# A change to a kernel

A Trainium2 kernel in raw Bass. Each change is traced through the code before it is run; then its result is given, and at the end why.

## The inputs

From the reference program:

~~~python
D_MODEL = 1024
BATCH = 1
SEQ = 512
DEPTH = 2
DEC_BATCH = 8
DEC_SEQ = 4
PAST_LEN = 256
PAGE_SIZE = 128
N_MIXERS = 2
N_CONV_LAYERS = (DEPTH + N_MIXERS - 1) // N_MIXERS
N_NSA_LAYERS = DEPTH // N_MIXERS
CONV_WIDTH = 31
N_HEADS = 16
HEAD_DIM = D_MODEL // N_HEADS
KV_GROUPS = 4
GROUP_SIZE = N_HEADS // KV_GROUPS
N_BRANCH = 3
CMP_BLOCK = 32
CMP_STRIDE = 16
CMP_HIDDEN = 2 * HEAD_DIM
SEL_BLOCK = 64
N_SELECT = 16
WINDOW = 512
Q_BLOCK = 64
D_FF = 4 * D_MODEL
PLE_DIM = 256
ROPE_THETA = 10000.0
EPS = 1e-6
Q_COLS = N_HEADS * HEAD_DIM
KV_COLS = 2 * N_BRANCH * KV_GROUPS * HEAD_DIM
GATE_COLS = N_BRANCH * N_HEADS
NSA_IN_COLS = Q_COLS + KV_COLS + GATE_COLS
kernel_name = 'hybrid_conformer_nsa_decode_step'
~~~

The reference program's inputs, by name, type and shape:

~~~text
x_prompt: float32 [1, 512, 1024]
x_sample: float32 [8, 4, 1024]
state_conv: float32 [1, 8, 30, 1024]
cache_k_cmp: float32 [1, 20, 128, 4, 64]
cache_v_cmp: float32 [1, 20, 128, 4, 64]
cache_k_sel: float32 [1, 20, 128, 4, 64]
cache_v_sel: float32 [1, 20, 128, 4, 64]
state_k_win: float32 [1, 8, 256, 4, 64]
state_v_win: float32 [1, 8, 256, 4, 64]
page_table: int32 [8, 2]
p_prompt: float32 [2, 1, 512, 256]
p_sample: float32 [2, 8, 4, 256]
norm_mix_pre: float32 [2, 1024]
norm_mix_post: float32 [2, 1024]
norm_ffn_pre: float32 [2, 1024]
norm_ffn_post: float32 [2, 1024]
conv_w_in: float32 [1, 1024, 2048]
conv_b_in: float32 [1, 2048]
conv_w_dw: float32 [1, 31, 1024]
conv_b_dw: float32 [1, 1024]
conv_ln_g: float32 [1, 1024]
conv_ln_b: float32 [1, 1024]
conv_w_out: float32 [1, 1024, 1024]
conv_b_out: float32 [1, 1024]
nsa_w_in: float32 [1, 1024, 2608]
nsa_b_gate: float32 [1, 48]
nsa_pe_k: float32 [1, 32, 64]
nsa_pe_v: float32 [1, 32, 64]
nsa_wk_c1: float32 [1, 2048, 128]
nsa_wk_c2: float32 [1, 128, 64]
nsa_wv_c1: float32 [1, 2048, 128]
nsa_wv_c2: float32 [1, 128, 64]
nsa_w_o: float32 [1, 1024, 1024]
ffn_w_in: float32 [2, 1024, 4096]
ffn_w_out: float32 [2, 4096, 1024]
ple_w_gate: float32 [2, 1024, 1024]
ple_w_proj: float32 [2, 256, 1024]
~~~

## The kernel

This version passes the check below. Parts that the changes do not touch are left out, as marked.

~~~python
from contextlib import ExitStack
import concourse.bass as bass
from concourse import mybir
F32 = mybir.dt.float32
F32R = mybir.dt.float32r
BF16 = mybir.dt.bfloat16
I32 = mybir.dt.int32
ALU = mybir.AluOpType
ACT = mybir.ActivationFunctionType
AX = mybir.AxisListType
ds = bass.ds
P = 128
D = 1024
NC = D // P
SEQ = 512
DB, DT = 8, 4
NS = DB * DT
T = SEQ + NS
HT = T // 2
NH, HD, KG = 16, 64, 4
GQ = NH // KG
PAST, PAGE = 256, 128
NPAGE = PAST // PAGE
# ... lines 24 to 30 stand in the diff
NSLABCOL = 256
SLAB = NC * NSLABCOL
EPS = 1e-6
SCALE = HD ** -0.5
NEG = -1e30
FLOOR = -1e28
XP = CW - 1 + SEQ
XS = (CW - 1 + DT) * DB
XC = XP + XS
QT = SEQ // P
# ... lines 41 to 43 left out
C_ID, C_ROT, C_COS, C_SIN = 0, 128, 256, 256 + T
# ... lines 45 to 52 left out
C_ONE = C_SEL + 4 * 128
# ... lines 54 to 57 left out
class Link:
    def __init__(self, eng, chain):
        self.eng, self.chain, self.count, self.var, self.per = eng, chain, {}, None, {}
    def loop(self, var, **per):
        self.var, self.per, self.start = var, per, dict(self.count)
    def end(self, trips):
        for s, n in self.count.items():
            p = n - self.start.get(s, 0)
            assert p == self.per.get(s.name, 0), (s.name, p)
            self.count[s] = self.start.get(s, 0) + p * trips
# ... lines 68 to 70 left out
    def last(self):
        return self.count.get(self.chain, 0)
    def __call__(self, ins, s=None, wait=True):
        s = self.chain if s is None else s
        self.count[s] = self.count.get(s, 0) + 1
        ins.then_inc(s, 1)
        if wait:
            n = self.count[s]
            self.eng.wait_ge(s, n if self.var is None else self.var * self.per[s.name] + n)
def trunk(nc, a, o):
    ctx = ExitStack()
    with ctx:
# ... lines 83 to 116 left out
        F = sb("sub_out", [P, NC, T])
# ... lines 118 to 121 left out
        TMP = [sb(f"tmp{i}", [P, T]) for i in range(4)]
        RS = sb("rstd", [P, T])
        QV = sb("inv_var", [P, T])
        CST = sb("consts", [P, C_ALL])
# ... lines 126 to 136 left out
        ID = CST[:, C_ID:C_ID + P]
        ONE = CST[:, C_ONE:C_ONE + P]
        (XTOK, STT, WDT, VROW), e = over(f_at, ("x_tok", [P, NTT, D], F32), ("state_tok", [120, 2, D], F32),
                                         ("wdw_rows", [CW, D], F32), ("vec_rows", [V_ALL, P], F32))
        assert e <= end_at, (e, end_at)
        (XIN, PRD), e = over(h_at, ("conv_in", [P, NC, XC], F32), ("tap_products", [P, 2, NS * CW], F32))
        assert e <= f_at
        (PTOK,), e = over(g_at, ("ple_tok", [P, NTT, PLE], F32))
        (CST_OUT,), e = over(e, ("conv_state_rows", [32, 2, D], F32))
        assert e <= end_at
        TW = P // TURNS
        (WDS, DG, IDT), e = over(g_at, ("w_dw_turned", [P, TURNS - 1, NC, 32], F32), ("tap_diag", [P, 16, TW], F32), ("ident_tile", [P, TW], F32))
# ... lines 149 to 220 left out
        PS = ctx.enter_context(nc.psum_tensor("ps", [P, 8, 512], F32))
# ... lines 222 to 225 left out
        blk_free = sem("blk_free")
# ... lines 227 to 231 left out
        S = {n: sem(n) for n in (
            "ld_const", "ld_id", "x_rows", "xs_lo", "st_full", "st_used", "r_rows", "ld_vec", "ld_state", "ld_p",
            "row_sq", "row_rstd", "r_act", "xs_tmp", "w0_raw",  "ld_wdt", "w0_hi", "w0_lo", "bank_full", "bank_free", "x_scaled", "masks",
            "xs_hi", "xs_full", "y_full", "glu_used", "conv_done",
            "dev_ready", "dev_used", "sq_ready", "sq_sum", "sq_used", "var_ready", "std_ready", "stat_ready", "stat_used", "r_ready", "xh_ready",
            "rsq_ready", "rsq_used", "rsum_ready",
            "hid_sq", "hid_hi", "h_ready", "mean_ready", "silu_ready",
            "diag_ready", "diag_used", "tap_weights", "tap_full", "tap_used", "cs_rows", "y_rows", "ple_full", "ple_lo", "ple_hi",
# ... lines 240 to 262 left out
        def ffn_stages(l):
            out = []
            for q in range(FF // D):
                out.append((cols(a["ffn_w_in"][l, :, q * D:(q + 1) * D]), 4))
                out.append((cols(a["ffn_w_out"][l, q * D:(q + 1) * D, :]), 4))
# ... lines 268 to 280 left out
        B_CONV, B_CONVO, B_FFN0 = 2, 18, 26
# ... lines 282 to 285 left out
        def end_phase(eng, k):
            eng.drain().then_inc(phase, 1)
            eng.wait_ge(phase, 4 * k)
        def split_hi(act, s, par, half, before):
            act.wait_ge(w_raw[par], half * 32 + 32)
            act.wait_ge(blk_full, before)
            act.activation(WH[par][:, :], RAW[par][:, :], ACT.Copy).then_inc(w_hi, 1)
# ... lines 293 to 296 left out
        def blk(par):
            return PS[:, 2 * par:2 * par + 2, 0:HT]
        def two(t):
            return t.rearrange("p (h n) -> p h n", h=2)
# ... lines 301 to 306 left out
        HALVES = (slice(0, HT), slice(HT, T))
        def pe_block(pe, par, bpar, b, s, mb, xh, xl, ready, x0, nk=NC, width=NSLABCOL,
                     mb_step=P):
            pe.wait_ge(blk_free, b - 1)
            if mb == 0:
                pe.wait_ge(w_lo, s + 1)
            for k in range(nk):
                if ready is not None:
                    pe.wait_ge(ready, x0 + k + 1)
                m = three_products(pe, [PS[:, 2 * bpar + h, 0:HT] for h in range(2)], k, k == 0, k == nk - 1,
                                   k * width + mb * mb_step, xh, xl, par, HALVES)
            m.then_inc(blk_full, 1)
        def pe_slab_by_chunk(pe, s, b, xh, xl, ready, x0):
            pe.wait_ge(blk_free, b)
            pe.wait_ge(w_lo, s + 1)
            for k in range(NC):
                pe.wait_ge(ready, x0 + k + 1)
                for mb in range(2):
                    m = three_products(pe, [PS[:, 2 * mb + h, 0:HT] for h in range(2)], k, k == 0, k == NC - 1,
                                       k * NSLABCOL + mb * P, xh, xl, s % 2, HALVES)
                    if k == NC - 1:
                        m.then_inc(blk_full, 1)
        def pe_linear(pe, s0, b0, x0):
            pe_slab_by_chunk(pe, s0, b0, XH, XL, x_ready, x0)
            for j in range(1, 4):
                for mb in range(2):
# ... lines 333 to 342 stand in the diff
            n = TAPS[c]
            for j in range(0, n, TURNS):
                pe.wait_ge(S["diag_ready"], FIRST[c] + j + TURNS)
                for r in range(TURNS):
                    k = j + r
# ... lines 348 to 355 stand in the diff
            for r in range(1, TURNS):
                n = P - r * TW
                sp.dma_start(dst(r)[0:n], x[r * TW:P]).then_inc(done, 16)
                sp.dma_start(dst(r)[n:P], x[0:r * TW]).then_inc(done, 16)
        def diags_act(act, c, first, end):
            for j in range(first, end):
                r = j % TURNS
                act.wait_ge(S["diag_used"], FIRST[c] + j + 1)
                act.activation(DG[:, (FIRST[c] + j) % N_DG, :], IDT[:, :], ACT.Copy,
                               scale=WDS[:, r - 1, c, j:j + 1] if r else WDW[:, c, j:j + 1]).then_inc(S["diag_ready"], 1)
        def act_split_ahead(act, i, s0, b0, h, per=2):
# ... lines 367 to 375 left out
        STAT = PS[:, 4:6, 0:HT]
        def sq_tile(n, c):
            return RS[:, :] if c == 0 else (G[:, c, :] if n == 2 else TMP[c % 2][:, :])
# ... lines 379 to 382 left out
        def sq_dve(dve, L, n, c):
            dve.wait_ge(S["sq_ready"], 8 * n + c + 1)
            L(dve.tensor_tensor(RS[:, :], RS[:, :], sq_tile(n, c), ALU.add), S["sq_sum"])
        def pe_ones(pe, src, first, last):
            for h, c in enumerate(HALVES):
                m = pe.matmul(PS[:, 4 + h, 0:HT], ONE, src[:, c], start=first, stop=last)
            return m
        def sum_pe(pe, n, m):
            pe.wait_ge(S["stat_used"], m)
# ... lines 392 to 398 left out
        def rstd_act(act, L, used):
            L.count[S["stat_used"]] = used - 1
            L(act.activation(two(TMP[3][:, :]), STAT, ACT.Ln, bias=EPS_COL, scale=1.0 / D), S["stat_used"])
            L(act.activation(RS[:, :], TMP[3][:, :], ACT.Exp, scale=-0.5), S["std_ready"], wait=False)
# ... lines 403 to 406 left out
        def residual_dve(dve, L, gpost, gnext, nr, nx):
            def low(c):
# ... lines 409 to 412 left out
                else:
                    L(dve.scalar_tensor_tensor(XL[:, c, :], R[:, c, :], vec(gnext + c), XH[:, c, :].bitcast(F32),
                                               ALU.mult, ALU.subtract), x_ready, wait=False)
            scaled = {}
            for c in range(NC + 2):
                if c < NC:
                    if c >= 2:
                        dve.wait_ge(S["r_ready"], 8 * nr + c - 1)
                    L(dve.scalar_tensor_tensor(TMP[2 + c % 2][:, :], F[:, c, :], vec(gpost + c), RS[:, :], ALU.mult, ALU.mult),
                      wait=False)
                    scaled[c] = L.last()
                if 1 <= c <= NC:
                    L.need(scaled[c - 1])
                    L(dve.tensor_tensor(R[:, c - 1, :], R[:, c - 1, :], TMP[2 + (c - 1) % 2][:, :], ALU.add), S["r_ready"],
# ... lines 427 to 429 left out
        def residual_act(act, L, gnext, nr, nx):
            for c in range(NC):
                act.wait_ge(S["r_ready"], 8 * nr + c + 1)
                scale = {} if gnext is None else {"scale": vec(gnext + c)}
                L(act.activation(XH[:, c, :], R[:, c, :], ACT.Copy, **scale), S["xh_ready"], wait=False)
# ... lines 435 to 438 left out
        def rsq_dve(dve, L, l, c):
            dve.wait_ge(S["rsq_ready"], 8 * l + c + 1)
            L(dve.tensor_tensor(QV[:, :], QV[:, :], RS[:, :], ALU.add), S["rsq_used"])
        def ffn_pe(pe, l, s0, b0, nx, nsq, m):
# ... lines 443 to 455 left out
            for c in range(2):
                for t in range(QT):
                    pe.transpose(PS[:, 6 + c, t * P:(t + 1) * P], PTOK[:, t, c * P:(c + 1) * P], ID)
            for c in range(2):
                m_ = pe.transpose(PS[:, 4, c * NS:(c + 1) * NS], PTOK[0:NS, QT, c * P:(c + 1) * P], ID[0:NS, 0:NS])
# ... lines 461 to 468 left out
            pe.wait_ge(S["stat_used"], m)
# ... lines 470 to 508 left out
        def ffn_act(act, L, l, s0, b0, nx, nr, nsq, nstd, last):
            h0 = 32 * l
            def quarter(q, square=None, squares=False):
                for j in range(8):
# ... lines 513 to 516 left out
                    if j < 4:
                        for mb in range(2):
                            c = 2 * j + mb
                            if c == 0:
                                act.wait_ge(blk_free, q * 16 + b0)
# ... lines 522 to 524 left out
                            act.activation(two(TMP[mb][:, :]), blk(mb), ACT.Relu).then_inc(blk_free, 1)
                            act.wait_ge(S["hid_sq"], q * 8 + (h0 + c + 1))
                            L(act.activation(HH[:, c, :], TMP[2 + mb][:, :], ACT.Copy), S["hid_hi"], wait=False)
# ... lines 528 to 532 left out
            for c in range(2):
                L(act.activation(PH[:, c, 0:SEQ], PS[:, 6 + c, :], ACT.Copy), S["ple_hi"], wait=False)
            L(act.activation(PH[:, :, SEQ:T], PLE_S, ACT.Copy), S["ple_hi"], wait=False)
# ... lines 536 to 543 left out
            def square(c):
                act.wait_ge(blk_free, 48 + b0 + 8 + c + 1)
# ... lines 546 to 552 left out
            def ple(m):
                act.wait_ge(blk_full, b + m + 1)
                act.activation(two(G[:, m, :]), blk(m % 2), ACT.Copy).then_inc(blk_free, 1)
# ... lines 556 to 558 left out
            L(act.activation(RS[:, :], TMP[3][:, :], ACT.Exp, scale=-0.5), S["std_ready"], wait=False)
            ple(1)
            for c in range(NC):
# ... lines 562 to 564 left out
                L(act.activation(XH[:, c, :], R[:, c, :], ACT.Copy), S["xh_ready"], wait=False)
            for j in range(4):
# ... lines 567 to 569 left out
                for mb in range(2):
# ... lines 571 to 573 left out
                    act.activation(two(TMP[mb][:, :]), blk(mb), ACT.Sigmoid).then_inc(blk_free, 1)
# ... lines 575 to 584 left out
        def ffn_dve(dve, L, l, s0, b0, nx, nr, gpost, nsq, nstd, last):
            h0 = 32 * l
            def quarter(q, first=False, sums=False):
                for j in range(8):
# ... lines 589 to 595 left out
                    for mb in range(2):
                        c = 2 * (j % 4) + mb
                        if j < 4:
                            L.count[blk_free] = L.count.get(blk_free, 0) + 1
                            dve.wait_ge(blk_free, q * 16 + (b0 + c + 1))
# ... lines 601 to 626 left out
            L(dve.scalar_tensor_tensor(two(TMP[2][:, :]), STAT, 1.0 / D, two(QV[:, :]), ALU.mult, ALU.add), S["stat_used"], wait=False)
            dve.drain().then_inc(S["var_ready"], 1)
# ... lines 629 to 631 left out
            for j in range(4):
                if not (last and j == 3):
                    split_lo(dve, s + 2 + j, (s + 2 + j) % 2)
                for mb in range(2):
                    c = 2 * j + mb
                    dve.wait_ge(blk_free, b + 8 + c + 1)
# ... lines 638 to 642 left out
        def load_p(pool, l):
            pool.dma_start(PTOK[:, 0:QT, :], a["p_prompt"][l, 0].rearrange("(t p) d -> p t d", p=P)).then_inc(S["ld_p"], 16)
            pool.dma_start(PTOK[0:NS, QT, :], a["p_sample"][l].rearrange("b t d -> (b t) d")).then_inc(S["ld_p"], 16)
        def conv_states(pool):
            pool.dma_start(o["conv_state_s"][0, :, 0:CW - 1 - DT, :], a["state_conv"][0, :, DT:CW - 1, :]).then_inc(stores_pool, 16)
            pool.wait_ge(S["cs_rows"], 4)
            pool.dma_start(o["conv_state_p"][0, 0], CST_OUT[0:CW - 1, 0, :]).then_inc(stores_pool, 16)
            for t in range(DT):
                pool.dma_start(o["conv_state_s"][0, :, CW - 1 - DT + t, :], CST_OUT[t * DB:(t + 1) * DB, 1, :]).then_inc(stores_pool, 16)
# ... lines 652 to 672 left out
        def nsa_kv_stores(sp):
            names = ("k_cmp", "v_cmp", "k_sel", "v_sel", "k_win", "v_win")
            for s, n in enumerate(names):
                sp.dma_start(o[n + "_p"][0, 0].rearrange("(t p) g d -> p t (g d)", p=P), KV[:, s, 0:QT, :]).then_inc(stores, 16)
                if s < 4:
                    sp.dma_start(o[n + "_s"][0].rearrange("b t g d -> (b t) (g d)"), KV[0:NS, s, QT, :]).then_inc(stores, 16)
# ... lines 679 to 694 left out
        def proj_pe(pe):
# ... lines 696 to 701 left out
            pe.wait_ge(S["stat_used"], 6)
            for h in range(2):
                turned_q(h, h)
            with pe.Fori(0, 3) as i:
                for h in range(2):
                    par = (SK + h) % 2
                    for tt in range(NTT):
                        n = NTT * h + tt
                        pe.wait_ge(blk_free, i * (2 * NTT) + (B_KV + n - 1))
# ... lines 711 to 733 left out
        def proj_act(act, L):
# ... lines 735 to 741 left out
            with act.Fori(0, 2) as i:
                for h in range(2):
                    act_split_ahead(act, i, S_NSA, B_Q, h)
                    for mb in range(2):
                        act.wait_ge(blk_full, i * 4 + (B_Q + 2 * h + mb + 1))
                        act.activation(QC[:, ds(i * 4 + (2 * h + mb), 1), :].rearrange("p o (h n) -> p (o h) n", h=2),
                                       blk(mb), ACT.Copy, scale=SCALE).then_inc(blk_free, 1)
            act.wait_ge(S["kv_zero"], 1)
            with act.Fori(0, 3) as i:
                for h in range(2):
                    act_split_ahead(act, i, SK, B_KV, h, per=NTT)
                    for tt in range(NTT):
                        n = NTT * h + tt
                        act.wait_ge(blk_full, i * (2 * NTT) + (B_KV + n + 1))
                        act.activation(KV[0:rows_of(tt), ds(i * 2 + h, 1), tt, :].rearrange("p o n -> p (o n)"),
                                       PS[0:rows_of(tt), 2 * (n % 2), 0:256], ACT.Copy).then_inc(blk_free, 1)
# ... lines 758 to 761 left out
        def proj_dve(dve, L):
# ... lines 763 to 775 left out
            def rope_q(c, n, h):
                row = lambda t: t[:, ds(c, 1), :].rearrange("p o n -> p (o n)")
                dve.wait_ge(S["rot_full"], n)
                L(dve.tensor_tensor(RS[:, :], row(QC), CST[:, C_COS:C_COS + T], ALU.mult), wait=False)
# ... lines 780 to 791 left out
        def proj_pool(pool, L):
# ... lines 793 to 803 left out
            for s in (2, 4):
                pool.wait_ge(blk_free, B_KV + NTT * (s + 1))
# ... lines 806 to 819 left out
        def cmp_pe(pe):
# ... lines 821 to 893 left out
            pe.wait_ge(blk_free, B_WO)
# ... lines 895 to 914 left out
        def cmp_act(act, L):
            def high(n):
                for j in range(BANKS[n]):
# ... lines 918 to 920 left out
                    L(act.activation(hi, src, ACT.Copy), S["xt_hi"], wait=False)
            act.wait_ge(S["pe_full"], 1)
            for kv in range(2):
                L(act.activation(XTH[kv][:, :, 256:258], PEV[:, kv], ACT.Copy), S["pe_hi"], wait=False)
# ... lines 925 to 927 left out
            for n, (kv, h) in enumerate(GROUPS):
# ... lines 929 to 941 left out
                elif n == 4:
                    for m in range(4):
                        act.wait_ge(S["kt_full"], m + 1)
                        out, src = key_rows(m, 0)
                        L(act.activation(out, src, ACT.Copy), S["kt_a"], wait=False)
# ... lines 947 to 949 left out
        def cmp_dve(dve, L):
# ... lines 951 to 956 left out
            for br in range(2):
                L(dve.tensor_tensor(SELC[HD:P, br:br + 1], CST[HD:P, C_ID + HD + 2 * br:C_ID + HD + 2 * br + 1],
                                    CST[HD:P, C_ID + HD + 2 * br + 1:C_ID + HD + 2 * br + 2], ALU.add), wait=False)
# ... lines 960 to 999 left out
        def samp_pe(pe):
# ... lines 1001 to 1030 left out
            def probs(t):
# ... lines 1032 to 1042 left out
                pe.transpose(PS[0:32, 7, 2 * P:3 * P], c_[:, :], ID).then_inc(S["s_pt"], 1)
# ... lines 1044 to 1060 left out
            def turn(t):
                pe.wait_ge(S["os_ready"], t + 1)
                pe.transpose(PS[:, 6, 0:P], OS[t % 2][:, :], ID).then_inc(S["s_ot"], 1)
# ... lines 1064 to 1083 left out
        def samp_act(act, L):
            def keys(t):
                for bb in range(2):
                    act.wait_ge(S["kb_full"], 4 * t + 2 * bb + 1)
                    L(act.activation(KTB[bb][:, 0, :, :], PS[:, 4, :].rearrange("p (a n) -> p a n", a=2), ACT.Copy), S["ktb_a"], wait=False)
# ... lines 1089 to 1095 left out
            def turned(t):
# ... lines 1097 to 1099 left out
                L(act.activation(PTA[t % 2][:, :, :], PS[:, 6, :].rearrange("p (a n) -> p a n", a=4), ACT.Copy), S["pta"], wait=False)
            def out(t):
# ... lines 1102 to 1104 left out
                L(act.activation(OS[t % 2][:, :], O_S, ACT.Copy), S["os_ready"], wait=False)
            def out_t(t):
                act.wait_ge(S["s_ot"], t + 1)
                L(act.activation(OTS[:, t, :], PS[:, 6, 0:P], ACT.Copy), S["ots_ready"], wait=False)
# ... lines 1109 to 1122 left out
        def samp_dve(dve, L):
# ... lines 1124 to 1131 left out
            def scale(t):
# ... lines 1133 to 1137 left out
                for br in range(2):
                    L(dve.tensor_scalar(PS_[t % 2][:, br, :], PS_[t % 2][:, br, :], soft_cols(t, 12 + br), None, ALU.mult), wait=False)
# ... lines 1140 to 1303 left out
        def prompt_act(act, L):
            act.preload_act_table_set("natural_log_exp_and_others")
            for half in range(2):
                own = slice(half * HD, half * HD + HD)
                L(act.activation(QA[0][own, half, :], QR[own, 0, 0:SEQ], ACT.Copy), S["q_cast"], wait=False)
                L(act.activation(QB[0][0:HD, half, :], QR[own, 0, 0:SEQ], ACT.Copy), S["q_cast"], wait=False)
# ... lines 1310 to 1326 left out
            def cmp_turned(g):
# ... lines 1328 to 1330 left out
                L(act.activation(PCT[:, g % 2, :], PS[:, 7, :], ACT.Copy), S["c_T_used"], wait=False)
# ... lines 1332 to 1352 left out
        def prompt_dve(dve, L):
            def keys(g):
# ... lines 1355 to 1357 left out
                else:
                    for br in range(2):
                        L(dve.tensor_scalar(kb[HD:P, br, :].rearrange("p (o n) -> p o n", n=P),
                                            ONE[HD:P, :].rearrange("p (o n) -> p o n", o=1).broadcast_to([HD, QT, P]),
                                            SELC[HD:P, br:br + 1], None, ALU.mult), wait=False)
# ... lines 1363 to 1494 left out
        def nsa_act(act, L):
# ... lines 1496 to 1502 left out
            for c in range(NC):
                act.wait_ge(S["o_used"], c + 1)
                L(act.activation(XH[:, c, :], QC[:, c, :], ACT.Copy), S["xh_ready"], wait=False)
# ... lines 1506 to 1546 left out
        def _(sp):
# ... lines 1548 to 1550 left out
            sp.dma_start(XTOK[0:NS, QT, :], a["x_sample"].rearrange("b t d -> (b t) d")).then_inc(ld_x[QT], 16)
# ... lines 1552 to 1559 left out
            for n_stage, (src, n) in enumerate(STAGES):
                if s == S_WO:
# ... lines 1562 to 1574 left out
                    sp.wait_ge(blk_free, B_WO)
# ... lines 1576 to 1585 left out
                elif s == 0:
# ... lines 1587 to 1593 left out
                    sp.dma_start(CST[:, P:C_ALL], a["consts"][:, P:C_ALL]).then_inc(S["ld_const"], 16)
# ... lines 1595 to 1599 left out
                    for u in range(NC):
                        sp.wait_ge(S["glu_used"], u + 3)
                        turn_loads(sp, lambda r: XT[r - 1][:, u % 2, :], XIN[:, u, 0:XP], turned[u % 2])
# ... lines 1603 to 1613 left out
            for half in range(2):
                d = slice(half * 512, half * 512 + 512)
                for tt in range(NTT):
# ... lines 1617 to 1619 left out
                    else:
                        sp.dma_start(o["y_sample"].rearrange("b t d -> (b t) d")[:, d], YTOK[0:NS, QT, d]).then_inc(stores, 16)
# ... lines 1622 to 1624 left out
        def _(pe):
            pe.drain().then_inc(blk_full, 2)
            pe.wait_ge(S["ld_id"], 16)
            for tt in range(QT):
                pe.wait_ge(ld_x[tt], 16)
                for h in range(2):
                    for c in range(4):
                        m = pe.transpose(PS[:, 2 * tt + h, c * P:(c + 1) * P], XTOK[:, tt, (4 * h + c) * P:(4 * h + c + 1) * P], ID)
# ... lines 1633 to 1635 left out
            for c in range(NC):
                m = pe.transpose(PS[:, 0, c * NS:(c + 1) * NS], XTOK[0:NS, QT, c * P:(c + 1) * P], ID[0:NS, 0:NS])
# ... lines 1638 to 1640 left out
            pe.transpose(PS[:, 1, 0:V_ALL], VROW[:, :], ID[0:V_ALL, 0:V_ALL]).then_inc(S["bank_full"], 1)
            def scaled(c):
# ... lines 1643 to 1648 left out
                for tt in range(QT):
                    m = pe.transpose(PS[:, 4 + c % 4, tt * P:(tt + 1) * P], XTOK[:, tt, c * P:(c + 1) * P], ID)
                m.then_inc(S["bank_full"], 1)
            def tap_rows():
                pe.wait_ge(S["ld_wdt"], 16)
                pe.wait_ge(x_ready, NC)
                for c in range(NC):
                    m = pe.transpose(PS[:, 4, c * 32:c * 32 + CW], WDT[:, c * P:(c + 1) * P], ID[0:CW, 0:CW])
                m.then_inc(S["bank_full"], 1)
            def states():
                pe.wait_ge(S["ld_state"], 16)
                pe.wait_ge(S["bank_free"], 2)
                for c in range(NC):
                    for h in range(2):
                        m = pe.transpose(PS[:, 4 + c // 2, (c % 2) * 240 + h * 120:(c % 2) * 240 + (h + 1) * 120],
                                         STT[:, h, c * P:(c + 1) * P], ID[0:120, 0:120])
                    if c % 2:
                        m.then_inc(S["st_full"], 1)
            def glu_block(u, mb):
                pe_block(pe, u % 2, mb, B_CONV + 2 * u + mb, S_CONV + u, mb, XH, XL, None, 0, width=P, mb_step=D)
            pe.drain().then_inc(S["diag_used"], N_DG)
# ... lines 1670 to 1673 left out
            for c in range(NC):
                m = pe.transpose(PS[:, 3, c * NS:(c + 1) * NS], XTOK[0:NS, QT, c * P:(c + 1) * P], ID[0:NS, 0:NS])
# ... lines 1676 to 1681 left out
            pe.wait_ge(blk_free, B_CONV - 1)
            pe.wait_ge(S["w0_lo"], 1)
            for k in range(NC):
# ... lines 1685 to 1687 left out
                m = three_products(pe, [PS[:, h, 0:HT] for h in range(2)], k, k == 0, k == NC - 1, k * P, XH, XL, 0, HALVES)
            m.then_inc(blk_full, 1)
            tap_rows()
            pe.wait_ge(S["xs_tmp"], 1)
            pe.wait_ge(w_lo, 1)
            glu_block(0, 1)
            states()
            for u in range(1, NC):
                for mb in range(2):
                    glu_block(u, mb)
                taps_pe(pe, u - 1)
            taps_pe(pe, NC - 1)
            pe.wait_ge(blk_free, B_CONVO)
            def states_out(h):
                c0, n = ((SEQ, CW - 1), (XP + (CW - 1) * DB, NS))[h]
                for half in range(2):
                    for c in range(4):
                        m = pe.transpose(PS[0:n, 2 + half, c * P:(c + 1) * P], XIN[:, half * 4 + c, c0:c0 + n], ID)
                    m.then_inc(S["bank_full"], 1)
            def means(first, end):
                for c in range(first, end):
                    for h, cc in enumerate(HALVES):
                        m = pe.matmul(PS[:, h, 0:HT], ONE, F[:, c, cc], start=c == 0, stop=c == NC - 1)
                return m
            states_out(0)
            pe.wait_ge(S["ld_const"], 16)
            pe.wait_ge(S["conv_done"], NC - 2)
            pe.wait_ge(S["tap_used"], NC - 2 + TAP_SETS)
            means(0, NC - 2)
            pe.wait_ge(S["cs_rows"], 2)
            states_out(1)
            pe.wait_ge(S["conv_done"], NC)
            pe.wait_ge(S["tap_used"], NC + TAP_SETS)
            means(NC - 2, NC).then_inc(S["stat_ready"], 1)
            for c in range(NC):
                pe.wait_ge(S["dev_ready"], c + 1)
                pe_ones(pe, TMP[c % 2], c == 0, c == NC - 1).then_inc(S["dev_used"], 1)
            pe_linear(pe, S_CONVO, B_CONVO, 8 * 1)
            sum_pe(pe, 0, 2)
            last_pe(pe, 0)
            ffn_pe(pe, 0, S_FFN0, B_FFN0, 2, 1, 3)
            gate_pe(pe, 0, S_FFN0, B_FFN0, 3)
            sum_pe(pe, 2, 5)
            last_pe(pe, 2)
            nsa_pe(pe)
        @block.scalar
        def _(act):
            L = Link(act, chain["act"])
            act.preload_act_table_set("sqrt_and_others")
            act.wait_ge(S["masks"], 1)
            def rows_copy(tt):
                act.wait_ge(S["x_rows"], 2 * tt + 2)
                L(act.activation(R[:, 4:8, tt * P:(tt + 1) * P], PS[:, 2 * tt + 1, :].rearrange("p (c n) -> p c n", c=4),
                                 ACT.Copy), S["r_act"], wait=False)
            for tt in range(NTT):
                act.wait_ge(ld_x[tt], 16)
                rows = P if tt < QT else NS
                L(act.activation(JNK[0:rows, :], XTOK[0:rows, tt, :], ACT.Square, accum_out=SS5[0:rows, tt:tt + 1]))
                L(act.activation(SS5[0:rows, tt:tt + 1], SS5[0:rows, tt:tt + 1], ACT.Sqrt, scale=1.0 / D, bias=SS5[0:rows, 7:8]),
# ... lines 1747 to 1750 left out
            act.activation(WH[0][:, 0:D], RAW[0][:, 0:D], ACT.Copy).then_inc(S["w0_hi"], 1)
            def high(c):
                act.wait_ge(S["bank_full"], 2 + c)
                L(act.activation(XH[:, c, 0:SEQ], PS[:, 4 + c % 4, :], ACT.Copy, scale=vec(V_MPRE + c)), S["xh_ready"], wait=False)
# ... lines 1755 to 1757 left out
            L(act.activation(TMP[2][:, 0:256], PS[:, 3, 0:256], ACT.Copy), S["xs_tmp"], wait=False)
            high(1)
            act.wait_ge(S["row_rstd"], NTT + 1)
            L(act.activation(XH[:, :, SEQ:T], TMP[2][:, 0:256].rearrange("p (c n) -> p c n", c=NC), ACT.Copy), S["xs_hi"], wait=False)
# ... lines 1762 to 1764 left out
            act.activation(WH[0][:, D:2 * D], RAW[0][:, D:2 * D], ACT.Copy).then_inc(w_hi, 1)
# ... lines 1766 to 1769 left out
            def glu(u):
# ... lines 1771 to 1773 left out
                act.activation(two(TMP[2 * p][:, :]), blk(0), ACT.Identity,
                               bias=VEC[:, u + V_BIN:u + V_BIN + 1]).then_inc(blk_free, 1)
                act.wait_ge(blk_full, b + 2)
                act.activation(two(TMP[2 * p + 1][:, :]), blk(1), ACT.Sigmoid,
                               bias=VEC[:, u + V_BIN + NC:u + V_BIN + NC + 1]).then_inc(blk_free, 1)
                if u < NC - 1:
                    split_hi(act, u + 2, p, (u + 2) // 2, b + 2)
            glu(0)
            act.wait_ge(S["tap_weights"], 32 * (TURNS - 1))
            act.wait_ge(S["bank_free"], 3)
            for u in range(1, NC):
                diags_act(act, u - 1, 0, N_DG)
                glu(u)
                diags_act(act, u - 1, N_DG, TAPS[u - 1])
            diags_act(act, NC - 1, 0, TAPS[NC - 1])
            for h, n in enumerate((CW - 1, NS)):
                act.wait_ge(S["bank_full"], 12 + 2 * h)
                for half in range(2):
                    L(act.activation(CST_OUT[0:n, h, half * 512:(half + 1) * 512], PS[0:n, 2 + half, :], ACT.Copy),
                      S["cs_rows"], wait=False)
            act.preload_act_table_set(LOG_EXP)
            for c in range(NC):
                act.wait_ge(S["mean_ready"], 1 + c)
                if c >= 2:
                    act.wait_ge(S["dev_used"], c - 1)
                L(act.activation(TMP[c % 2][:, :], F[:, c, :], ACT.Square), S["dev_ready"], wait=False)
            act.wait_ge(S["dev_used"], NC)
            rstd_act(act, L, 2)
            for c in range(NC):
                act.wait_ge(S["silu_ready"], c + 1)
                L(act.activation(TMP[c % 2][:, :], TMP[c % 2][:, :], ACT.Silu, scale=vec(V_LNG + c), bias=vec(V_LNB + c)))
                L(act.activation(XH[:, c, :], TMP[c % 2][:, :], ACT.Copy), S["xh_ready"], wait=False)
            for j in range(4):
                t = S_CONVO + j + 1
                split_hi(act, t, t % 2, t // 2, B_CONVO + 2 * j)
                for mb in range(2):
                    c = 2 * j + mb
                    act.wait_ge(blk_full, B_CONVO + c + 1)
                    L.count[blk_free] = B_CONVO + c
                    L(act.activation(two(F[:, c, :]), blk(mb), ACT.Identity, bias=vec(V_BOUT + c)), blk_free)
                    sq_act(act, L, 0, c, F[:, c, :])
            act.preload_act_table_set(LOG_EXP)
            act.wait_ge(S["sq_used"], 1)
            rstd_act(act, L, 3)
            residual_act(act, L, V_FPRE, 0, 2)
            ffn_act(act, L, 0, S_FFN0, B_FFN0, 2, 1, 1, 2, False)
            nsa_act(act, L)
        @block.vector
        def _(dve):
            L = Link(dve, chain["dve"])
            L(dve.memset(SS5[:, 0:6], 1.0), wait=False)
            L(dve.memset(SS5[:, 6:7], EPS ** 1.5), wait=False)
            L(dve.memset(SS5[:, 7:8], EPS), S["masks"])
            dve.drain().then_inc(S["glu_used"], 2)
            L.count[S["glu_used"]] = 2
            def scale_rows(tt):
                rows = P if tt < QT else NS
# ... lines 1831 to 1833 left out
                L(dve.tensor_scalar(XTOK[0:rows, tt, :], XTOK[0:rows, tt, :], SS5[0:rows, tt:tt + 1], None, ALU.mult), S["x_scaled"],
# ... lines 1835 to 1851 left out
            dve.tensor_tensor(WL[0][:, 0:D], RAW[0][:, 0:D], WH[0][:, 0:D].bitcast(F32), ALU.subtract).then_inc(S["w0_lo"], 1)
            def low(c):
                dve.wait_ge(S["xh_ready"], c + 1)
                L(dve.scalar_tensor_tensor(XL[:, c, 0:SEQ], PS[:, 4 + c % 4, :], vec(V_MPRE + c), XH[:, c, 0:SEQ].bitcast(F32),
                                           ALU.mult, ALU.subtract), x_ready, wait=False)
            low(0)
            dve.wait_ge(S["xs_tmp"], 1)
            tv = TMP[2][:, 0:256].rearrange("p (c n) -> p c n", c=NC)
            L(dve.tensor_tensor(tv, tv, VEC[:, V_MPRE:V_MPRE + NC].rearrange("p (c o) -> p c o", o=1).broadcast_to([P, NC, NS]),
                                ALU.mult), S["row_rstd"])
# ... lines 1862 to 1867 left out
            dve.tensor_tensor(WL[0][:, D:2 * D], RAW[0][:, D:2 * D], WH[0][:, D:2 * D].bitcast(F32), ALU.subtract).then_inc(w_lo, 1)
            for c in range(6, NC):
                low(c)
            L(dve.memset(WDW[:, :, :], 0.0))
            dve.wait_ge(S["bank_full"], 10)
            L(dve.tensor_copy(WDW[:, :, 0:CW], PS[:, 4, 0:256].rearrange("p (c j) -> p c j", j=32)[:, :, 0:CW]), S["bank_free"])
            split_lo(dve, 1, 1)
            def state_columns():
                for c in range(NC):
                    dve.wait_ge(S["st_full"], c // 2 + 1)
                    L(dve.tensor_copy(XIN[:, c, XP:XP + 240].rearrange("p (j b) -> p b j", b=DB),
                                      PS[:, 4 + c // 2, (c % 2) * 240:(c % 2) * 240 + 240].rearrange("p (b j) -> p b j", b=DB)),
                      S["st_used"], wait=False)
                dve.drain().then_inc(S["tap_used"], TAP_SETS)
                L.count[S["tap_used"]] = TAP_SETS
                L(dve.tensor_reduce(IDT[:, :], ID.rearrange("p (g n) -> p n g", g=TURNS), AX.X, ALU.add), S["bank_free"], wait=False)
            def windows(x):
                x = x[:, XP:XC]
                return bass.AP(x.tensor, x.offset, [x.ap[0], [1, NS], [DB, CW]])
            done = {}
            def gate(c):
                xin, ta, tg = XIN[:, c, :], TMP[2 * (c % 2)], TMP[2 * (c % 2) + 1]
                dve.wait_ge(blk_free, B_CONV + 2 * c + 2)
                L(dve.tensor_tensor(xin[:, CW - 1:XP], ta[:, 0:SEQ], tg[:, 0:SEQ], ALU.mult), wait=False)
                L(dve.tensor_tensor(xin[:, XP + 240:XC].rearrange("p (t b) -> p b t", b=DB),
                                    ta[:, SEQ:T].rearrange("p (b t) -> p b t", b=DB),
                                    tg[:, SEQ:T].rearrange("p (b t) -> p b t", b=DB), ALU.mult), S["glu_used"])
            def tap(c, j):
                out, x, w = F[:, c, 0:SEQ], XIN[:, c, j:j + SEQ], WDW[:, c, j:j + 1]
                if j == TAPS[c]:
                    ins = dve.tensor_scalar(out, x, w, VEC[:, c + V_BDW:c + V_BDW + 1], ALU.mult, ALU.add)
                else:
                    L.need(done[c])
                    ins = dve.scalar_tensor_tensor(out, x, w, out, ALU.mult, ALU.add)
                L(ins, wait=False)
                done[c] = L.last()
            def products(c):
                w = WDW[:, c:c + 1, 0:CW].broadcast_to([P, NS, CW])
                L(dve.tensor_tensor(PRD[:, c % 2, :].rearrange("p (n j) -> p n j", j=CW), windows(XIN[:, c, :]), w, ALU.mult), wait=False)
                done["s"] = L.last()
            def products_sum(c):
                s = F[:, c, SEQ:T].rearrange("p (b t) -> p t b", b=DB)
                L.need(done["s"])
                L(dve.tensor_reduce(s, PRD[:, c % 2, :].rearrange("p (t b j) -> p t b j", b=DB, j=CW), AX.X, ALU.add), wait=False)
                done["s"] = L.last()
            def products_bias(c):
# ... lines 1914 to 1925 stand in the diff
                    if i < len(new):
                        tap(*new[i])
                    if i < len(old):
                        tap(*old[i])
            rest = []
            for c in range(NC):
                gate(c)
                own = [(c, j) for j in range(TAPS[c], CW)]
                n = (len(own) + 1) // 2
                taps(rest[:5], own[:n][:5])
                if c < NC - 1:
                    split_lo(dve, c + 2, c % 2)
                taps(rest[5:], own[5:n])
                rest = own[n:]
                if c == 0:
# ... lines 1941 to 1955 stand in the diff
            L(dve.tensor_copy(CMPB[:, :], CST[:, C_CMP:C_CMP + QT * 32]), S["masks"], wait=False)
            L(dve.tensor_copy(NMB[:, :], CST[:, C_NM:C_NM + 128]), S["masks"], wait=False)
            L(dve.tensor_copy(CMSB[:, :], CST[:, C_CMS:C_CMS + 32]), S["masks"])
            dve.wait_ge(S["stat_ready"], 1)
            L(dve.tensor_scalar(two(TMP[3][:, :]), blk(0), 1.0 / D, None, ALU.mult), S["stat_used"])
            for c in range(NC):
                L(dve.tensor_tensor(F[:, c, :], F[:, c, :], TMP[3][:, :], ALU.subtract), S["mean_ready"], wait=False)
            rstd_dve(dve, 1)
            for c in range(NC + 1):
                if 2 <= c < NC:
                    dve.wait_ge(x_ready, NC + c - 1)
                if c < NC:
                    L(dve.tensor_tensor(TMP[c % 2][:, :], F[:, c, :], RS[:, :], ALU.mult), S["silu_ready"], wait=False)
                if c:
                    dve.wait_ge(S["xh_ready"], NC + c)
                    L(dve.tensor_tensor(XL[:, c - 1, :], TMP[(c - 1) % 2][:, :], XH[:, c - 1, :].bitcast(F32),
                                        ALU.subtract), x_ready, wait=False)
# ... lines 1973 to 1983 left out
        def _(pool):
            L = Link(pool, chain["pool"])
            L(pool.memset(XIN[:, :, 0:CW - 1], 0.0))
            pool.drain().then_inc(blk_free, 2)
# ... lines 1988 to 1992 left out
            pool.wait_ge(S["tap_full"], NC)
# ... lines 1994 to 2008 left out
def _consts():
# ... lines 2010 to 2025 left out
    for t in range(NTT):
        n = P if t < QT else NS
# ... lines 2028 to 2062 left out
~~~

## The check

Each version is built for the chip and then run in the instruction-level simulator with its race detector on. The run must end, and the outputs must be finite and agree with the reference within bounds. A version can fail by a data race, a semaphore race, a deadlock, NaN or inf, wrong values, a read of memory that it has not written, or a refusal by the build. The simulator fills memory that was never written with NaN and refuses most reads of bytes that still belong to an earlier tile. The race detector takes semaphore waits and drains, with what follows from them, as order. Queue order serves between TensorE's matmuls and transposes, except in the row-tile case below; on another engine it does not order a compute instruction's write after an earlier compute instruction's read, whatever the distance. It also counts as data races, when nothing orders them, two engines on one PSUM bank and 32-partition quadrant, reads included; two matmuls from different row tiles of one tiling mode into one bank and quadrant; and two Pool instructions in which different Q7 cores both read or both write the same 16 partitions, the cores being counted from each operand's start partition. A wait on an engine's compute instruction covers its earlier compute instructions. Most reads of SBUF or PSUM bytes last written under another tensor's name are refused, padding included.

## Change 1, to the kernel above

~~~diff
--- before.py
+++ after.py
@@ -24,7 +24,7 @@
 NPOOL = 20
 CW = 31
 TURNS = 4
-TAPS = (20, 20, 20, 20, 20, 20, 24, 28)
+TAPS = (16, 16, 16, 16, 16, 16, 24, 28)
 FF = 4 * D
 PLE = 256
 CH = 128
@@ -333,10 +333,10 @@
                     pe_block(pe, (s0 + j) % 2, mb, b0 + 2 * j + mb, s0 + j, mb, XH, XL, None, 0)
         N_DG = 16
         FIRST = [sum(TAPS[:c]) for c in range(NC)]
-        TAP_SETS = 4 // TURNS
+        TAP_SETS = 2
         assert all(t % TURNS == 0 for t in TAPS)
-        def tap_bank(c, r):
-            return 4 + TURNS * (c % TAP_SETS) + r
+        def tap_bank(c):
+            return 4 + c % TAP_SETS
         def taps_pe(pe, c):
             pe.wait_ge(turned[c % 2], 32 * (TURNS - 1) * (c // 2 + 1))
             pe.wait_ge(S["tap_used"], c + 1)
@@ -348,8 +348,8 @@
                     x = XT[r - 1][:, c % 2, k:k + SEQ] if r else XIN[:, c, k:k + SEQ]
                     for row in range(TURNS):
                         i, q = slice(row * TW, row * TW + TW), (row + r) % TURNS
-                        m = pe.matmul(PS[q * TW:q * TW + TW, tap_bank(c, r), :], DG[i, (FIRST[c] + k) % N_DG, :], x[i],
-                                      start=j == 0, stop=j == n - TURNS)
+                        m = pe.matmul(PS[q * TW:q * TW + TW, tap_bank(c), :], DG[i, (FIRST[c] + k) % N_DG, :], x[i],
+                                      start=k == 0, stop=k == n - 1)
                 m.then_inc(S["diag_used"], TURNS)
             pe.drain().then_inc(S["tap_full"], 1)
         def turn_loads(sp, dst, x, done):
@@ -1914,12 +1914,10 @@
                 L.need(done["s"])
                 L(dve.tensor_scalar(F[:, c, SEQ:T], F[:, c, SEQ:T], VEC[:, c + V_BDW:c + V_BDW + 1], None, ALU.add),
                   S["conv_done"], wait=False)
-            def add_pe(c, k):
-                if k == 0:
-                    dve.wait_ge(S["tap_full"], c + 1)
+            def add_pe(c):
+                dve.wait_ge(S["tap_full"], c + 1)
                 L.need(done[c])
-                L(dve.tensor_tensor(F[:, c, 0:SEQ], F[:, c, 0:SEQ], PS[:, tap_bank(c, k), :], ALU.add),
-                  S["tap_used"] if k == TURNS - 1 else None, wait=False)
+                L(dve.tensor_tensor(F[:, c, 0:SEQ], F[:, c, 0:SEQ], PS[:, tap_bank(c), :], ALU.add), S["tap_used"], wait=False)
                 done[c] = L.last()
             def taps(old, new):
                 for i in range(max(len(old), len(new))):
@@ -1941,15 +1939,11 @@
                     state_columns()
                 products(c)
                 if c:
-                    add_pe(c - 1, 0)
+                    add_pe(c - 1)
                 products_sum(c)
-                if c:
-                    for k in range(1, TURNS):
-                        add_pe(c - 1, k)
                 products_bias(c)
             taps(rest, [])
-            for k in range(TURNS):
-                add_pe(NC - 1, k)
+            add_pe(NC - 1)
             dve.wait_ge(S["ld_const"], 16)
             L(dve.tensor_copy(IDB[:, :], CST[:, C_ID:C_ID + P]), S["masks"], wait=False)
             L(dve.tensor_copy(CAUB[:, :], CST[:, C_CAU:C_CAU + P]), S["masks"], wait=False)
~~~

### Trace

1. The diff, hunk by hunk.
 - `TAPS`: first six entries go from 20 to 16, which moves the TensorE/VectorE share of the 31 taps, `FIRST`, the `DG` ring indices and the `diag_used`/`diag_ready` counts.
 - `TAP_SETS` goes from `4 // TURNS` = 1 to 2, and `tap_bank(c, r)` becomes `tap_bank(c)` = 4 + c % 2 (PSUM banks 4 and 5, semaphore `tap_used`).
 - `taps_pe`: all four turns r write `PS[q*TW:.., tap_bank(c), :]`, with flags `start=k == 0`, `stop=k == n - 1`.
 - `add_pe(c)`: one VectorE add per channel chunk instead of four, each incrementing `tap_used`.
 - The loop over c and the tail call `add_pe` once each.

2. `TAPS` first. `assert all(t % TURNS == 0 ...)` holds for 16, 24 and 28. `FIRST` becomes 0, 16, 32, 48, 64, 80, 96, 120. VectorE takes `own = [(c, j) for j in range(TAPS[c], CW)]`: 15 taps for c = 0, starting at j = 16. There `if j == TAPS[c]` writes `F[:, c, 0:SEQ]` with the bias, before any accumulating tap. Here n = 8, so taps 16..23 run at c = 0 and the seven left run during c = 1, all before `add_pe(0)` in that trip. For c = 7 there are 3 taps, n = 2, and the last one runs in `taps(rest, [])`. TensorE covers taps 0..15, so each tap is counted once.

3. Could the `DG` ring stall? ScalarE waits for `diag_used` >= FIRST[c]+j+1, and TensorE starts it at `N_DG` = 16. Chunk 0: j = 0..15 needs 1..16, present at once. Then `diags_act(act, 0, 16, 16)` is empty. Chunk 1: j = 0 needs 17, met after the first j group of `taps_pe(0)` raises it to 20. Before `glu(2)` ScalarE needs up to 32, which is all of `taps_pe(0)`, and that precedes `glu_block(2, ..)` on TensorE. Chunk 6: the first 16 need 97..112 and the count after chunk 5 is 96+16 = 112. The remaining 8, after `glu(7)`, need 113..120, supplied by `taps_pe(6)` itself as it goes: its first four groups need only `diag_ready` 100..112. Chunk 7: its first 16 need up to 136 = 120+16. The last 12 need up to 148, supplied by that chunk's own groups. No cycle appears.

4. `tap_used` now. `state_columns` does `dve.drain().then_inc(S["tap_used"], TAP_SETS)`, giving 2, and sets the Link count to 2. `taps_pe(c)` waits for c + 1: chunk 0 needs 1, chunk 1 needs 2, both covered by the drain. Chunk 2 needs 3, which is `add_pe(0)`, the reader of bank 4. Chunk 7 needs 8, which is `add_pe(5)`, the reader of bank 5. The final count is 10, and `pe.wait_ge(S["tap_used"], NC + TAP_SETS)` asks for 10; the earlier wait asks for 8 = NC - 2 + 2. The counts agree.

5. Does VectorE read a bank that TensorE is writing? `add_pe(c)` waits for `tap_full` >= c + 1, raised by `pe.drain()` after the chunk's matmuls. While VectorE reads bank 4 for chunk 0, TensorE may be writing bank 5 for chunk 1. The next writer of bank 4 is chunk 2, held by step 4. The state transposes that used banks 4 to 7 were read before the drain. This place is ordered. The add has one PSUM and one SBUF input, fp32, legal on VectorE.

6. The accumulation flags. For r = 0, k = 0 the four rows write quadrants q = 0, 1, 2, 3, all with start set, so each quadrant of the bank has its bits cleared and is overwritten once. For r = 1, k = 1, start is false and the values add. The last write of each quadrant is k = 15 at r = 3 with stop. Per bank and quadrant that is one group of 16 matmuls, mathematically the sum of all taps over the four turns. In issue order the numbers would be right.

7. Which row tile writes which quadrant? Operands are `DG[i, ...]` and `x[i]` with `i` = 32·row .. 32·row+32, and the output starts at partition 32·q. Each is a 32-row tile at position (32·row, 32·q), with q = (row + r) % 4. For c = 0, bank 4:
 - r = 0: (row 0→q0), (1→q1), (2→q2), (3→q3).
 - r = 1: (0→q1), (1→q2), (2→q3), (3→q0).
 - r = 2: (0→q2), (1→q3), (2→q0), (3→q1).
 - r = 3: (0→q3), (1→q0), (2→q1), (3→q2).
 So quadrant 0 of bank 4 is written by row tiles 0, 3, 2, 1 in turn. Before the change r selected the bank 4 + r, so a bank and quadrant saw only row tile (q - r) % 4; now all four share it.

8. Does anything order those writes? Between r = 0 and r = 1 the loop body holds only `pe.matmul` calls. The one wait inside is `pe.wait_ge(S["diag_ready"], FIRST[c] + j + TURNS)` per j group, on ScalarE's progress. `m.then_inc(S["diag_used"], TURNS)` feeds ScalarE, and `pe.drain()` comes only after the whole chunk. Within group j = 0 nothing at all separates the matmul at r = 0, row 1 (to q1) from r = 1, row 0 (to q1), three instructions later. The Trainium skill's PSUM page ("PSUM — Partial Sum Buffer") states that two TensorE writes from different row tiles of one tiling mode into one bank and quadrant raise the collision error at four or more fp32 columns. Here there are 512 columns. Queue order is excluded by the check across row tiles, so the pair is unordered.

9. Could an earlier failure arise? `taps_pe(0)` runs after `glu_block(1, 1)`, and the edits before it only touch counts, traced in steps 2 to 4. No new tensor is allocated, no tile shape grows, and every `PS` region read is written by start matmuls first. The mean and state transposes on banks 0 to 3 are untouched.

10. Weighing: the collision among row tiles in `taps_pe` occurs in the first group of the first chunk, on every schedule, with no wait between. The values would be finite and right in issue order, so the forecast is a data race reported on PSUM bank 4, from the first two turns.

Verdict before the run: it fails with a data race (chance of passing: 4 in 100).

### Result

The version failed with a data race.

~~~text
PsumBankConflict: PSUM bank conflict (core 0): PE WRITE(ps) and the earlier PE WRITE(ps) both use PSUM bank 4, partitions 32-63, and nothing orders them: the earlier instruction is PE instruction #299 and engine PE is only synchronized with PE instructions through #201. PSUM collision: two Tensor Engine matmuls from different row tiles (stationary operands at SBUF partitions 32 and 0, tiling mode 32x32) write the same PSUM bank quadrant (partitions 32-63 and 32-63) without ordering. The PE array runs different row tiles of one tiling mode concurrently; on trn2 this is NRT error 1004 (PSUM_COLLISION) at 4 or more fp32 columns per matmul and silently wrong sums at 1-2 columns.
Prior Instruction I-1870 :  PE Matmult out=[dt.float32@ps_set+133120:[[4096, 32], [1, 512]]] in=[dt.float32@conv_in_83_set+208384:[[6512, 32], [1, 512]], dt.float32@tap_diag_88_set+16384:[[512, 32], [1, 32]]] start_tensor_calc=True stop_tensor_calc=False tile_size=(32, 32) tile_position=(32, 32) 
Current Instruction I-1873 :  PE Matmult out=[dt.float32@ps_set+133120:[[4096, 32], [1, 512]]] in=[dt.float32@conv_in_turned1_90_set+1:[[1084, 32], [1, 512]], dt.float32@tap_diag_88_set+32:[[512, 32], [1, 32]]] start_tensor_calc=False stop_tensor_calc=False tile_size=(32, 32) tile_position=(0, 32) 
~~~

## Trying a fix

Steps 7 and 8 found it: prior I-1870, tile_position (32, 32), is `r` = 0, `row` = 1 on `conv_in`; current I-1873, (0, 32), is `r` = 1, `row` = 0 on `conv_in_turned1`. Both write bank 4, partitions 32-63. In a shared bank each quadrant needs one row tile, hence unturned inputs and weights.

~~~diff
--- before.py
+++ after.py
@@ -346,8 +346,8 @@
                 for r in range(TURNS):
                     k = j + r
-                    x = XT[r - 1][:, c % 2, k:k + SEQ] if r else XIN[:, c, k:k + SEQ]
+                    x = XIN[:, c, k:k + SEQ]
                     for row in range(TURNS):
-                        i, q = slice(row * TW, row * TW + TW), (row + r) % TURNS
-                        m = pe.matmul(PS[q * TW:q * TW + TW, tap_bank(c), :], DG[i, (FIRST[c] + k) % N_DG, :], x[i],
+                        i = slice(row * TW, row * TW + TW)
+                        m = pe.matmul(PS[i, tap_bank(c), :], DG[i, (FIRST[c] + k) % N_DG, :], x[i],
                                       start=k == 0, stop=k == n - 1)
                 m.then_inc(S["diag_used"], TURNS)
@@ -360,8 +360,7 @@
         def diags_act(act, c, first, end):
             for j in range(first, end):
-                r = j % TURNS
                 act.wait_ge(S["diag_used"], FIRST[c] + j + 1)
                 act.activation(DG[:, (FIRST[c] + j) % N_DG, :], IDT[:, :], ACT.Copy,
-                               scale=WDS[:, r - 1, c, j:j + 1] if r else WDW[:, c, j:j + 1]).then_inc(S["diag_ready"], 1)
+                               scale=WDW[:, c, j:j + 1]).then_inc(S["diag_ready"], 1)
         def act_split_ahead(act, i, s0, b0, h, per=2):
             s = s0 + h + 1
~~~

Every quadrant of banks 4 and 5 now receives tap products from its own row tile only, so queue order serves, and `k == 0` still starts each group once. Diagonal weights and inputs name the same channels. The semaphore counts, the two sets and the single add stay. The turned copies are still loaded and waited for, though unread, so XT reuse keeps its order. The remaining risk is a fault in aliased memory or left-out lines that the collision hid. Chance of passing: 88 in 100.

The patched version passed the check.

The run confirms that one row tile per quadrant closes the fault with one bank and one add per chunk; it was not run on a chip. "each quadrant needs one row tile" is too strong: waits or drains between turns would also order the writes. The patch cures the fault but gives up the turned tile positions. The turned copies and `WDS` now feed no product. The `turned` wait still serves: the loads it counts are issued after `sp.wait_ge(S["glu_used"], u + 3)`, and for c >= 1 no other printed wait puts the matmuls' reads of `XIN[:, c, ...]` after the writes of `gate(c)`. If the loads go, `taps_pe` can wait for `glu_used` >= c + 3 instead.

## Why change 1 failed

The deciding rule is the Trainium skill's, on the page "PSUM — Partial Sum Buffer": two row tiles of one tiling mode may not write one bank and quadrant at the same time, and software must order them. Being one accumulation group does not exempt them. Before the change `4 + TURNS * (c % TAP_SETS) + r` protected these lines. A chip would be harmed: the run completes with error 1004.

The trace in hindsight. The forecast was right, for the right cause. Steps 7 and 8 decided it, and they hold.

Step 6 is false where it says "one group of 16 matmuls" and "The last write of each quadrant is k = 15": that holds for the first six chunks only. Chunks 6 and 7 have 24 and 28 matmuls per quadrant, and their last writes are at k = 23 and k = 27. Step 2's "TensorE covers taps 0..15" likewise holds for the first six chunks only; TensorE takes taps 0..23 of chunk 6 and 0..27 of chunk 7, and each tap is still counted once.

The recounted `FIRST`, `diag_used` and `tap_used` figures of steps 3 and 4 hold. The failing run stopped at the first pair and settled none of them. The patched version keeps those counts and passed, so they neither stall nor race there. It does not show that the turned matmuls would give right sums in issue order, since it no longer uses them.

To carry over. When a change makes row-tiled matmuls share a PSUM bank, list the row tile and quadrant of each write: two row tiles of one tiling mode on one bank and quadrant need real ordering, which TensorE queue order does not give, even inside one accumulation group.
